# A change to a kernel

A Trainium2 kernel in Tile for eight cores. Each change is traced through the code before it is run; then its result is given, and at the end why.

## The inputs

From the reference program:

~~~python
D_MODEL = 1024
BATCH = 1
SEQ = 256
DEPTH = 1
DEC_BATCH = 1
DEC_SEQ = 1024
PAST_LEN = 128
H_RET = 4
DK_RET = 128
DV_RET = 128
RET_CHUNK = 128
H_HG = 4
DK_HG = 128
DV_HG = 128
HG_CHUNK = 64
N_EXPERTS = 16
CAPACITY_FACTOR = 2
D_EXPERT = 2048
ROPE_BASE = 10000.0
NORM_EPS = 1e-6
RET_QK = H_RET * DK_RET
RET_V = H_RET * DV_RET
HG_K = H_HG * DK_HG
HG_V = H_HG * DV_HG
COL_SIZES = [RET_QK, RET_QK, RET_V, RET_V, HG_K, HG_V, HG_K, HG_K, HG_V, D_MODEL, D_MODEL]
D_IN = int(sum(COL_SIZES))
kernel_name = "hybrid_bidir_retention_hgrn2_ec_moe"
_drawn_inputs = setup_float32
def setup_float32(seed: int = 0) -> dict:
    key = jax.random.key(0)
    ks = jax.random.split(key, 24)
    nrm = lambda k, shape, scale: jax.random.normal(k, shape, jnp.float32) * scale
    gain = lambda k, shape: 1.0 + 0.01 * jax.random.normal(k, shape, jnp.float32)
    L, D = DEPTH, D_MODEL
    return {
        "x_prompt": nrm(ks[0], (BATCH, SEQ, D), 1.0),
        "x_sample": nrm(ks[1], (DEC_BATCH, DEC_SEQ, D), 1.0),
        "c_prompt": nrm(ks[2], (BATCH, D), 1.0),
        "c_sample": nrm(ks[3], (DEC_BATCH, D), 1.0),
        "w_ada": nrm(ks[4], (L, D, 6 * D), 0.5 * D ** -0.5),
        "b_ada": nrm(ks[5], (L, 6 * D), 0.01),
        "g_pre1": gain(ks[6], (L, D)),
        "g_post1": gain(ks[7], (L, D)),
        "w_in": nrm(ks[8], (L, D, D_IN), D ** -0.5),
        "gn_ret": gain(ks[9], (L, RET_V)),
        "gn_hg": gain(ks[10], (L, HG_V)),
        "lb_logits": nrm(ks[11], (L + 1, HG_K), 0.5),
        "w_br_ret": nrm(ks[12], (L, RET_V, D), RET_V ** -0.5),
        "w_br_hg": nrm(ks[13], (L, HG_V, D), HG_V ** -0.5),
        "w_out": nrm(ks[14], (L, D, D), D ** -0.5),
        "g_pre2": gain(ks[15], (L, D)),
        "g_post2": gain(ks[16], (L, D)),
        "w_router": nrm(ks[17], (L, D, N_EXPERTS), D ** -0.5),
        "w_gate": nrm(ks[18], (L, N_EXPERTS, D, D_EXPERT), D ** -0.5),
        "w_up": nrm(ks[19], (L, N_EXPERTS, D, D_EXPERT), D ** -0.5),
        "w_down": nrm(ks[20], (L, N_EXPERTS, D_EXPERT, D), D_EXPERT ** -0.5),
    }
def setup_float32(seed=0):
    import zlib
    import numpy as np
    out = dict(_drawn_inputs(seed))
    spreads = {}
    factors = {'g_pre1': 2.843,
     'g_post1': 3.163,
     'gn_ret': 6.272,
     'gn_hg': 5.029,
     'g_pre2': 2.682,
     'g_post2': 8.0}
    for name, (base, spread) in spreads.items():
        noise = np.random.default_rng([zlib.crc32(name.encode()), seed]).standard_normal(out[name].shape)
        drawn = base * np.exp(spread * noise) if base else spread * noise
        out[name] = __import__('jax').numpy.asarray(drawn.astype(out[name].dtype))
    for name, factor in factors.items():
        out[name] = (out[name] * factor).astype(out[name].dtype)
    return out
def setup_inputs():
    return {k: jnp.asarray(v).astype(jnp.bfloat16) for k, v in setup_float32(0).items()}
~~~

## The kernel

This version passes the check below. Parts that the changes do not touch are left out, as marked.

~~~python
import numpy as np
from concourse import mybir, bass, tile
from concourse.kernels.custom_comms.mesh import tile_mesh_reducescatter_device
from concourse.kernels.custom_comms.operand import DstId, remote_transfer
from concourse.libnrt import (
    TRN2_NUM_CORES_PER_NODE,
    PhysicalAddress,
    get_dma_mask_from_physical,
    logical_to_physical_core_id,
)
F32 = mybir.dt.float32
BF = mybir.dt.bfloat16
F16 = mybir.dt.float16
I32 = mybir.dt.int32
I16 = mybir.dt.int16
A = mybir.AluOpType
AF = mybir.ActivationFunctionType
G8 = [list(range(8))]
EPS = 1e-6
NT = 1680
def input_shard_spec():
    e8 = (None, ("core_a", "core_b", "hbm"), None, None)
    return {
        "x_prompt": (None, "hbm", None),
        "x_sample": (None, "hbm", None),
        "w_gate": e8,
        "w_up": e8,
        "w_down": e8,
    }
def _tables():
    tab = np.zeros((8, 128, NT), np.float32)
    inv = 1.0 / (np.float32(10000.0) ** (np.arange(64, dtype=np.float32) / np.float32(64)))
    for pid in range(8):
# ... lines 34 to 37 left out
        T = tab[pid]
# ... lines 39 to 57 left out
    cst = np.zeros((128, 128 + 128 + 64 + 64 + 128 + 2), np.float32)
# ... lines 59 to 67 left out
    for g in range(8):
        R = 2 * (g % 4) + g // 4
# ... lines 70 to 85 left out
def kernel(tc, ins, outs):
# ... lines 87 to 95 left out
    V, S, PE, PO, SP = nc.vector, nc.scalar, nc.tensor, nc.gpsimd, nc.sync
    es = ExitStack()
    def ag(dst, src, pat):
        with tc.collective(replica_groups=G8, shared_outs=[dst], sems=1) as cc:
            inc = cc.remote_dma_broadcast_einops(dst, src, remote_sem=cc.sems[0], repeat=pat)
            cc.wait_inc(cc.sems[0], inc, acquire=[dst])
    def pair(dst, src):
        with tc.collective(replica_groups=G8, shared_outs=[dst], sems=2) as cc:
            passed = cc.remote_sem_update_broadcast(cc.sems[1]).ins
            for arm in tc.SwitchCoreId([mybir.EngineType.Pool], n=4 * TRN2_NUM_CORES_PER_NODE):
                _p2p(cc, arm, arm.logical ^ 1, [(src, dst, 8)])
            cc.wait_inc(cc.sems[0], 8, acquire=[dst])
            cc.wait_inc(cc.sems[1], passed.remote_sem_inc(), acquire=[dst])
    with es:
        per = es.enter_context(tc.tile_pool(name="per", bufs=1))
        ps = es.enter_context(tc.tile_pool(name="ps", bufs=1, space=bass.MemoryType.PSUM))
        w1s, mes, zes = ExitStack(), ExitStack(), ExitStack()
        w1 = w1s.enter_context(tc.tile_pool(name="w1", bufs=1, side="right"))
        wzp = zes.enter_context(tc.tile_pool(name="wzp", bufs=1, side="right"))
        fr = mes.enter_context(tc.tile_pool(name="fr", bufs=1))
        def pst(tag, bufs, shape=(128, 512), dt=F32):
            return ps.tile(list(shape), dt, name=tag, tag=tag, bufs=bufs)
        def psS(shape=(128, 512), dt=F32):
            return pst("s", 3, shape, dt)
        def psP(shape=(128, 512), dt=F32):
            return pst("p", 2, shape, dt)
        def mt(nme, shape=(128, 640), dt=F32, tag=None, bufs=1):
            return fr.tile(list(shape), dt, name=nme, tag=tag or nme, bufs=bufs)
# ... lines 124 to 131 left out
        cst = per.tile([128, 514], F32, name="cst")
        PO.dma_start(out=cst[:], in_=cstd[:, :])
        IDF, ONF = cst[:, 0:128], cst[:, 128:256]
# ... lines 135 to 145 left out
        slot = {"kr": 0, "vr": 1, "ih": 2, "ff": 3, "fb": 4, "qr": 5, "qh": 6, "gr": 7, "gh": 8}
        tab = mt("tab", (128, NT))
        def lw(*nms):
            for nme in nms:
                SP.dma_start(out=wh[:, :, slot[nme], :], in_=wiv[:, :, bass.ds(h * 128 + gcol[nme], 128)])
        lw("ff")
        wz = wzp.tile([128, 8, 2048], BF, name="wz")
        wbr = w1.tile([128, 2, 4, 1024], BF, name="wbr")
        wo = w1.tile([128, 8, 1024], BF, name="wo")
        wr = per.tile([128, 8, 16], BF, name="wr")
        IDB = per.tile([128, 128], BF, name="IDB")
        V.tensor_copy(out=IDB[:], in_=IDF)
        IDH = per.tile([128, 128], F16, name="IDH")
        V.tensor_copy(out=IDH[:], in_=IDF)
        ONB = per.tile([128, 128], BF, name="ONB")
        V.tensor_copy(out=ONB[:], in_=ONF)
        ONS = per.tile([128, 128], BF, name="ONS")
        V.tensor_scalar(out=ONS[:], in0=ONF, scalar1=1.0 / 1024, scalar2=None, op0=A.mult)
        eps = per.tile([128, 1], F32, name="eps")
# ... lines 165 to 167 left out
        vc = per.tile([128, 100], F32, name="vc")
        V.tensor_copy(out=vc[:], in_=pv[:])
# ... lines 170 to 172 left out
        V.tensor_scalar(out=cs[:], in0=cs[:], scalar1=0.5, scalar2=0.5, op0=A.mult, op1=A.add)
        V.tensor_tensor(out=cs[:], in0=cs[:], in1=vc[:, 0:16], op=A.mult)
        ch = mt("ch", (128, 8, 4), F16)
        csv = cs[:].rearrange("p (s k) -> p k s", s=2)
        V.tensor_copy(out=ch[:, :, 0:2], in_=csv)
        V.tensor_tensor(out=ch[:, :, 2:4], in0=csv, in1=ch[:, :, 0:2], op=A.subtract)
        lb = per.tile([128, 4], F32, name="lb")
        V.tensor_tensor(out=lb[:, 3:4], in0=vc[:, 98:99], in1=vc[:, 99:100], op=A.subtract)
        S.activation(out=lb[:, 0:1], in_=lb[:, 3:4], func=AF.Tanh, scale=0.5)
        V.tensor_scalar(out=lb[:, 1:2], in0=lb[:, 0:1], scalar1=-0.25, scalar2=0.25, op0=A.mult, op1=A.add)
        V.tensor_scalar(out=lb[:, 2:3], in0=lb[:, 0:1], scalar1=0.25, scalar2=-0.25, op0=A.mult, op1=A.add)
        V.tensor_scalar(out=lb[:, 3:4], in0=lb[:, 0:1], scalar1=0.25, scalar2=0.75, op0=A.mult, op1=A.add)
        FSC, NFSC, FBI = lb[:, 1:2], lb[:, 2:3], lb[:, 3:4]
        gq = per.tile([128, 2], F32, name="gq")
        V.tensor_scalar(out=gq[:], in0=vc[:, 96:98], scalar1=0.25, scalar2=None, op0=A.mult)
        mods = per.tile([128, 48, 2], F32, name="mods")
        def late_loads(pay):
            dep = pay[0:1, 0, 0:1]
            def ld(out, in_, corner):
                PO.tensor_copy(out=corner, in_=dep)
                SP.dma_start(out=out, in_=in_)
            def lwd(*nms):
                for nme in nms:
                    ld(wh[:, :, slot[nme], :], wiv[:, :, bass.ds(h * 128 + gcol[nme], 128)], wh[0:1, 0, slot[nme], 0:1])
            lwd("fb", "gr", "gh")
            ld(tab[:], tabd[bass.ds(pid, 1), :, :].rearrange("a p n -> (a p) n"), tab[0:1, 0:1])
            lwd("vr", "ih", "kr")
            ld(wa[:, :, 256:768], adv[:, :, bass.ds(pid * 512 + 2048, 512)], wa[0:1, 0, 256:257])
# ... lines 201 to 209 left out
        def modpart(c0, n, m0):
            pm = psP((128, n, 4))
            for j in range(n):
                for k in range(8):
# ... lines 214 to 216 left out
            V.tensor_copy(out=pml[:], in_=pm[:, :, 2:4])
            V.tensor_tensor(out=pay[:], in0=pm[:, :, 0:2], in1=pml[:], op=A.add)
            dst = mt(f"md{n}", (128, 8, n * 2))
            ag(dst[:], pay[:].rearrange("p a b -> p (a b)"), "R p f -> S p R f")
            if n == 2:
                late_loads(pay)
            def take():
                V.tensor_tensor(out=mods[:, m0:m0 + 8 * n, :], in0=dst[:].rearrange("p r (n s) -> p (r n) s", s=2),
                                in1=vc[:, 48 + m0:48 + m0 + 8 * n].unsqueeze(2).to_broadcast([128, 8 * n, 2]), op=A.add)
            return take
        modpart(0, 2, 0)()
        s1 = per.tile([128, 8, 2], F32, name="s1")
        b82 = lambda x: x.unsqueeze(2).to_broadcast([128, 8, 2])
        V.scalar_tensor_tensor(out=s1[:], in0=mods[:, 8:16, :], scalar=1.0, in1=b82(gpre1), op0=A.add, op1=A.mult)
        sh1 = mods[:, 0:8, :]
        ss = mt("ss", (128, 5))
# ... lines 233 to 239 left out
        def rstd_small(dst, src, scale, n):
            S.activation(out=dst, in_=src, func=AF.Sqrt, scale=scale, bias=eps[0:n, :])
            V.reciprocal(out=dst, in_=dst)
# ... lines 243 to 245 left out
        V.tensor_copy(out=rsh[:], in_=rs[:])
        rshf = mt("rshf", (128, 5))
        V.tensor_copy(out=rshf[:], in_=rsh[:])
        rsl = mt("rsl", (128, 5))
        V.tensor_tensor(out=rsl[:], in0=rs[:], in1=rshf[:], op=A.subtract)
        DG = mt("DG", (128, 5, 2, 128), F16, tag="PB")
# ... lines 252 to 257 left out
        for kk in range(2):
            pp = psP((128, 4, 128))
            for k4 in range(4):
                k = kk * 4 + k4
                for i in range(2):
                    PE.matmul(pp[:, k4, :], xt[:, 0, k * 128:k * 128 + 128], DG[:, 0, i, :], start=(i == 0), stop=(i == 1))
            for k4 in range(4):
                k = kk * 4 + k4
                V.tensor_scalar(out=h32[:, k, :], in0=pp[:, k4, :], scalar1=s1[:, k, 0:1], scalar2=sh1[:, k, 0:1], op0=A.mult, op1=A.add)
        V.tensor_copy(out=hT[:, :, 0:128], in_=h32[:])
        V.tensor_tensor(out=hl[:], in0=h32[:], in1=hT[:, :, 0:128], op=A.subtract)
        for k in range(8):
            pq = psS()
            for j in range(4):
                for i in range(2):
# ... lines 273 to 275 left out
            else:
                V.tensor_scalar(out=hT[:, k, 128:640], in0=pq[:], scalar1=s1[:, k, 1:2], scalar2=sh1[:, k, 1:2], op0=A.mult, op1=A.add)
        ho = w1.tile([128, 8, 160], F16, name="ho")
        hol = w1.tile([128, 8, 32], F16, name="hol")
        V.tensor_copy(out=ho[:, :, 0:32], in_=hT[:, :, bass.ds(h * 32, 32)])
        V.tensor_copy(out=ho[:, :, 32:160], in_=hT[:, :, bass.ds(h * 128 + 128, 128)])
        V.tensor_copy(out=hol[:], in_=hl[:, :, bass.ds(h * 32, 32)])
        sz = w1.tile([128, 8, 2, 128], F16, name="sz")
        szp = w1.tile([128, 8, 2, 32], F32, name="szp")
        def zproj(m):
            pz = psS((128, 2, 160))
            for br in range(2):
                c0 = br * 1024 + m * 128
                for k in range(8):
                    w = wz[:, k, c0:c0 + 128]
                    if k == 7:
                        PE.matmul(pz[:, br, 0:32], w, hol[:, k, :], start=False, stop=False)
                    PE.matmul(pz[:, br, :], w, ho[:, k, :], start=(k == 0), stop=(k == 7))
                    if k < 7:
                        PE.matmul(pz[:, br, 0:32], w, hol[:, k, :], start=False, stop=False)
            S.activation(out=sz[:, m], in_=pz[:, :, 32:160], func=AF.Tanh, scale=0.5)
            S.activation(out=szp[:, m], in_=pz[:, :, 0:32], func=AF.Tanh, scale=0.5)
        def proj(nme):
            a, b = psS(), psP((128, 128))
            i = slot[nme]
            for k in range(8):
                w = wh[:, k, i, :]
                PE.matmul(a[:], w, hT[:, k, 128:640], start=(k == 0), stop=(k == 7))
                PE.matmul(b[:], w, hT[:, k, 0:128], start=(k == 0), stop=False)
                PE.matmul(b[:], w, hl[:, k, :], start=False, stop=(k == 7))
            return a, b
        def rot(nme, tag):
            a, b = proj(nme)
            r = mt("r" + nme, tag=tag)
            sw = mt("sw" + nme, tag="sw")
            for (o, src) in ((0, b), (128, a)):
                n = src.shape[-1]
                S.activation(out=sw[0:64, o:o + n], in_=src[64:128, :], func=AF.Copy)
                S.activation(out=sw[64:128, o:o + n], in_=src[0:64, :], func=AF.Copy)
                V.tensor_tensor(out=r[:, o:o + n], in0=src[:], in1=tab[:, o:o + n], op=A.mult)
            PO.tensor_tensor(out=sw[:], in0=sw[:], in1=tab[:, 640:1280], op=A.mult)
            V.tensor_tensor(out=r[:], in0=r[:], in1=sw[:], op=A.add)
            return r
        PP = mt("PP", (128, 2, 641))
        V.memset(PP[:, :, 0:1], 0.0)
        K1, sig, SG = {}, {}, {}
        for nme, sl in (("ff", 1), ("fb", 0)):
# ... lines 323 to 326 left out
            kx = mt("k" + nme)
            PO.tensor_scalar(out=kx[:], in0=sg[:], scalar1=NFSC, scalar2=FSC, op0=A.mult, op1=A.add)
            K1[sl], sig[sl] = kx, sg
        for nme in ("gr", "gh"):
            a, b = proj(nme)
            sg = mt("sg" + nme)
            for (o, src) in ((0, b), (128, a)):
                n = src.shape[-1]
                S.activation(out=sg[:, o:o + n], in_=src[:], func=AF.Tanh, scale=0.5)
                V.scalar_tensor_tensor(out=sg[:, o:o + n], in0=sg[:, o:o + n], scalar=1.0, in1=src[:], op0=A.add, op1=A.mult)
            SG[nme] = sg
        for sl in (1, 0):
            S.activation(out=sig[sl][:], in_=sig[sl][:], func=AF.Ln, scale=FSC, bias=FBI)
            V.tensor_tensor_scan(out=PP[:, sl, 1:641], data0=ONF[:, 0:1].to_broadcast([128, 640]), data1=sig[sl][:],
                                 initial=0.0, op0=A.mult, op1=A.add)
        take2 = modpart(256, 4, 16)
        Vc = mt("Vc", (128, 5, 128))
        In = mt("In", (128, 5, 128))
        VT = mt("VT", (128, 2, 5, 256), tag="wa")
# ... lines 346 to 348 left out
        for j in range(5):
            pn = psS((128, 256))
            for k in range(8):
                w2 = wh[:, k, 1:3, :].rearrange("p a c -> p (a c)")
# ... lines 353 to 357 left out
        V.tensor_scalar(out=vm[:], in0=vm[:], scalar1=1.0 / 128, scalar2=None, op0=A.mult)
        V.tensor_tensor(out=Vc[:], in0=Vc[:], in1=vm[:].unsqueeze(2).to_broadcast([128, 5, 128]), op=A.subtract)
        V.tensor_scalar(out=Vf[:, :, 0:128], in0=Vc[:], scalar1=tab[:, 1672:1673], scalar2=None, op0=A.mult)
        V.tensor_scalar(out=Vf[:, :, 128:256], in0=Vc[:], scalar1=tab[:, 1673:1674], scalar2=None, op0=A.mult)
        kr = rot("kr", "kr")
        e1 = mt("e1", (128, 2, 10))
        e2 = mt("e2", (128, 2, 10))
        gg = mt("gg", (128, 2, 9))
        KH, QE = {}, {}
        for sl in (1, 0):
# ... lines 368 to 370 left out
            V.tensor_tensor(out=d[:].rearrange("p (c i) -> p c i", i=64),
                            in0=Pz[:, sl:sl + 640].rearrange("p (c i) -> p c i", i=64),
                            in1=mid.unsqueeze(2).to_broadcast([128, 10, 64]), op=A.subtract)
            dk = mt(f"dk{sl}")
            sgn = 1.0 if sl == 1 else -1.0
# ... lines 376 to 386 left out
        V.tensor_tensor(out=e1[:], in0=mid2, in1=PP[:, :, 0:640:64], op=A.subtract)
        V.tensor_tensor(out=e2[:], in0=PP[:, :, 64:641:64], in1=mid2, op=A.subtract)
        V.tensor_tensor(out=gg[:], in0=PP[:, :, 96:640:64], in1=PP[:, :, 32:576:64], op=A.subtract)
# ... lines 390 to 399 left out
        E = mt("E", (128, 2, 4, 128))
        KN = mt("KN", (128, 5, 128))
        for j in range(5):
            pk = psP((128, 128))
            PE.transpose(pk[:], kr[:, j * 128:j * 128 + 128], IDF)
            S.activation(out=KN[:, j, :], in_=pk[:], func=AF.Copy)
        Rf = mt("Rf", (128, 5, 128))
        Rb = mt("Rb", (128, 5, 128))
        for j in range(5):
            pk = psP((128, 256))
            PE.matmul(pk[:], KN[:, j, :], Vf[:, j, :], start=True, stop=True)
            S.activation(out=TB[:, j, :], in_=pk[:], func=AF.Copy)
        gC = tab[:, 1674:1675]
        V.tensor_copy(out=E[:, :, 0, :], in_=TB[:, 0, :].rearrange("p (a b) -> p a b", a=2))
        V.tensor_copy(out=Rf[:, 2, :], in_=TB[:, 1, 0:128])
        for j in (2, 3, 4):
            o = Rf[:, j + 1, :] if j < 4 else E[:, 0, 1, :]
            V.scalar_tensor_tensor(out=o, in0=Rf[:, j, :], scalar=gC, in1=TB[:, j, 0:128], op0=A.mult, op1=A.add)
        V.tensor_copy(out=Rb[:, 3, :], in_=TB[:, 4, 128:256])
        for j in (3, 2, 1):
            o = Rb[:, j - 1, :] if j > 1 else E[:, 1, 1, :]
            V.scalar_tensor_tensor(out=o, in0=Rb[:, j, :], scalar=gC, in1=TB[:, j, 128:256], op0=A.mult, op1=A.add)
        SS = mt("SS", (128, 2, 10, 128), tag="xt")
        kn = {}
        for sl in (1, 0):
            kn[sl] = mt(f"kn{sl}", (128, 5, 128))
            for j in range(5):
                pk = psP((128, 128))
                PE.transpose(pk[:], KH[sl][:, j * 128:j * 128 + 128], IDF)
                if j % 2:
                    V.tensor_copy(out=kn[sl][:, j, :], in_=pk[:])
                else:
                    S.activation(out=kn[sl][:, j, :], in_=pk[:], func=AF.Copy)
        TP = [psP((128, 2, 128)) for _ in range(2)]
        TS = {1: [pst("ys", 2, (128, 4, 128)) for _ in range(2)], 0: [psS((128, 4, 128)) for _ in range(2)]}
        tmat = lambda sl, c: TP[c][:, sl, :] if c < 2 else TS[sl][c % 2][:, c // 2 - 1, :]
        for c in range(10):
            r = slice(64 * (c % 2), 64 * (c % 2) + 64)
            for sl in (1, 0):
                c_ = c if sl == 1 else (1 - c if c < 2 else 11 - c)
                r = slice(64 * (c_ % 2), 64 * (c_ % 2) + 64)
                PE.matmul(tmat(sl, c_), kn[sl][r, c_ // 2, :], In[r, c_ // 2, :], start=True, stop=True)
        PH2 = mt("PH2", (128, 5, 64), tag="sigff")
        zz = mt("zz", (128, 32))
        V.memset(zz[:], 0.0)
        pf = pst("yp", 1, (128, 5, 64))
        pb = psP((128, 5, 64))
        def hscores(sl, po):
            for c in range(10):
                b0, n, c0 = 64 * (c % 2), c // 2, c * 64
                kh, qe = KH[sl], QE[sl]
                lo, hi = slice(c0, c0 + 32), slice(c0 + 32, c0 + 64)
                if sl == 1:
                    PE.matmul(po[b0:b0 + 64, n, 32:64], kh[:, c0:c0 + 64], qe[:, hi], start=True, stop=True)
                    PE.matmul(po[b0:b0 + 32, n, 0:32], kh[:, lo], qe[:, lo], start=True, stop=True)
                    PE.matmul(po[b0 + 32:b0 + 64, n, 0:32], kh[:, hi], zz[:], start=True, stop=True)
                else:
                    PE.matmul(po[b0:b0 + 64, n, 0:32], kh[:, c0:c0 + 64], qe[:, lo], start=True, stop=True)
                    PE.matmul(po[b0 + 32:b0 + 64, n, 32:64], kh[:, hi], qe[:, hi], start=True, stop=True)
                    PE.matmul(po[b0:b0 + 32, n, 32:64], kh[:, lo], zz[:], start=True, stop=True)
        hscores(1, pf)
        zproj(0)
        hscores(0, pb)
        zproj(1)
        zproj(2)
        st8 = {}
        for seg, cc_ in (("p", [0, 1]), ("s", list(range(2, 10)))):
            for n in range(len(cc_)):
                for sl in (1, 0):
                    c = cc_[n] if sl == 1 else cc_[-1 - n]
                    pk = tmat(sl, c)
                    U = mt(f"U{sl}", (128, 128), tag=f"U{sl}", bufs=2)
                    if n == 0:
                        V.tensor_copy(out=U[:], in_=pk)
                    else:
                        pc, pU = st8[sl]
                        gi = min(c, pc)
                        V.scalar_tensor_tensor(out=U[:], in0=pU[:], scalar=gg[:, sl, gi:gi + 1], in1=pk, op0=A.mult, op1=A.add)
                        S.activation(out=SS[:, sl, c, :], in_=pU[:], func=AF.Copy, scale=gg[:, sl, gi:gi + 1])
                    st8[sl] = (c, U)
                    if n == len(cc_) - 1:
                        ee = (e2 if sl == 1 else e1)[:, sl, c:c + 1]
                        V.tensor_scalar(out=E[:, 1 - sl, 2 + (seg == "s"), :], in0=U[:], scalar1=ee, scalar2=None, op0=A.mult)
        snd = mt("snd", (128, 512), tag="kn0")
        V.tensor_copy(out=snd[:], in_=E[:, bass.ds(t, 1), :, :].rearrange("p a b c -> p (a b c)"))
        Sin = mt("Sin", (128, 4, 128))
        pair(Sin[:].rearrange("p a b -> p (a b)"), snd[:])
        PB = mt("PB", (128, 5, 128))
        V.memset(PB[:], 0.0)
        mb = lambda o: cst[:, o:o + 64].unsqueeze(1).to_broadcast([128, 5, 64])
        V.tensor_tensor(out=PH2[:], in0=pb[:], in1=mb(320), op=A.mult)
        for b0 in (0, 64):
            bs = slice(b0, b0 + 64)
            V.tensor_tensor(out=PB[bs, :, bs], in0=pf[bs], in1=mb(256)[bs], op=A.mult)
            V.tensor_tensor(out=PB[bs, :, bs], in0=PB[bs, :, bs], in1=PH2[bs], op=A.add)
        PT = mt("PT", (128, 5, 128), tag="sw")
        pp = psS()
        pp0 = psP((128, 128))
        for j in range(5):
            o = pp0[:] if j == 0 else pp[:, (j - 1) * 128:j * 128]
            PE.matmul(o, kr[:, j * 128:j * 128 + 128], qr[:, j * 128:j * 128 + 128], start=True, stop=True)
        V.tensor_tensor(out=PT[:, 0, :], in0=pp0[:], in1=tab[:, 1280:1408], op=A.mult)
        V.tensor_tensor(out=PT[:, 1:5, :], in0=pp[:].rearrange("p (a b) -> p a b", a=4),
                        in1=tab[:, 1280:1408].unsqueeze(1).to_broadcast([128, 4, 128]), op=A.mult)
        zproj(3)
        zproj(4)
        QBF = mt("QBF", (128, 2, 640), tag="wa")
        QC = mt("QC", tag="KN")
        t5 = lambda o: tab[:, o:o + 128].unsqueeze(1).to_broadcast([128, 5, 128])
        v5 = lambda x: x.rearrange("p (a b) -> p a b", a=5)
        V.tensor_tensor(out=v5(QBF[:, 1, :]), in0=v5(qr[:]), in1=t5(1408), op=A.mult)
        V.tensor_tensor(out=v5(QBF[:, 0, :]), in0=v5(qr[:]), in1=t5(1536), op=A.mult)
        V.tensor_tensor(out=v5(QC[:]), in0=v5(QBF[:, bass.ds(t, 1), :].rearrange("p a b -> p (a b)")),
                        in1=tab[:, 1664:1669].unsqueeze(2).to_broadcast([128, 5, 128]), op=A.mult)
        QCH = mt("QCH", tag="kn1")
        PPf = PP[:].rearrange("p a b -> p (a b)")
        rf = mt("rf", (128, 2))
        V.tensor_copy(out=rf[:, 0:1], in_=PPf[:, bass.ds(t * 513 + 128, 1)])
        V.tensor_copy(out=rf[:, 1:2], in_=PPf[:, bass.ds(t * 129 + 640, 1)])
        V.tensor_scalar(out=rf[:], in0=rf[:], scalar1=tab[:, 1676:1677], scalar2=None, op0=A.mult)
        V.tensor_copy(out=QCH[:], in_=PPf[:, bass.ds(t * 642, 640)])
        S.activation(out=QCH[:, 0:128], in_=QCH[:, 0:128], func=AF.Exp, scale=tab[:, 1675:1676], bias=rf[:, 0:1])
        S.activation(out=QCH[:, 128:640], in_=QCH[:, 128:640], func=AF.Exp, scale=tab[:, 1675:1676], bias=rf[:, 1:2])
        V.tensor_tensor(out=QCH[:], in0=QCH[:], in1=qh[:], op=A.mult)
        xo = mt("xo", (128, 2, 1024), BF, tag="wh")
        SP.dma_start(out=xo[:, 0, :], in_=ins["x_sample"][0, bass.ds(h * 128, 128), :])
        SP.dma_start(out=xo[0:32, 1, :], in_=ins["x_prompt"][0, bass.ds(h * 32, 32), :])
        x1 = per.tile([128, 8, 160], F32, name="x1")
        pxs = psP((128, 8, 128), BF)
        pxp = psP((128, 8, 32), BF)
        for k in range(8):
            PE.transpose(pxs[:, k, :], xo[:, 0, k * 128:k * 128 + 128], IDB[:])
            PE.transpose(pxp[:, k, :], xo[0:32, 1, k * 128:k * 128 + 128], IDB[0:32, 0:32])
        S.activation(out=x1[:, :, 32:160], in_=pxs[:], func=AF.Copy)
        S.activation(out=x1[:, :, 0:32], in_=pxp[:], func=AF.Copy)
        take2()
        gp1 = per.tile([128, 8, 2], F32, name="gp1")
        V.tensor_tensor(out=gp1[:], in0=mods[:, 16:24, :], in1=b82(gpost1), op=A.mult)
        s2 = per.tile([128, 8, 2], F32, name="s2")
        V.scalar_tensor_tensor(out=s2[:], in0=mods[:, 32:40, :], scalar=1.0, in1=b82(gpre2), op0=A.add, op1=A.mult)
        gv = per.tile([128, 3, 8, 2], F16, name="gv")
        V.tensor_tensor(out=gv[:, 0], in0=mods[:, 40:48, :], in1=b82(gpost2), op=A.mult)
        V.tensor_copy(out=gv[:, 1], in_=mods[:, 24:32, :])
        V.tensor_tensor(out=gv[:, 2], in0=mods[:, 24:32, :], in1=gv[:, 1], op=A.subtract)
        wrs = per.tile([128, 2, 8, 16], F32, name="wrs")
        shw = per.tile([128, 2, 16], F32, name="shw")
        for s_ in range(2):
            V.scalar_tensor_tensor(out=wrs[:, 1 - s_], in0=wr[:], scalar=-1.0, in1=s2[:, :, s_:s_ + 1].to_broadcast([128, 8, 16]), op0=A.mult, op1=A.mult)
            px = psP((128, 16))
            for k in range(8):
                for i in (1, 2):
                    PE.matmul(px[:], gv[:, i, k, s_:s_ + 1].to_broadcast([128, 128]), wr[:, k, :], start=(k == 0 and i == 1), stop=(k == 7 and i == 2))
            V.tensor_scalar(out=shw[:, 1 - s_, :], in0=px[:], scalar1=-1.0, scalar2=None, op0=A.mult)
        yrs = pst("ys", 2)
        yhs = pst("ys", 2)
        yp = pst("yp", 1, (128, 256))
        yro = lambda j: yp[:, 0:128] if j == 0 else yrs[:, (j - 1) * 128:j * 128]
        yho = lambda j: yp[:, 128:256] if j == 0 else yhs[:, (j - 1) * 128:j * 128]
        for j in range(5):
            o, qs = yro(j), slice(j * 128, j * 128 + 128)
            PE.matmul(o, Vc[:, j, :], PT[:, j, :], start=True, stop=False)
            if j >= 2:
                PE.matmul(o, Rf[:, j, :], QBF[:, 1, qs], start=False, stop=False)
            if 1 <= j <= 3:
                PE.matmul(o, Rb[:, j, :], QBF[:, 0, qs], start=False, stop=False)
            PE.matmul(o, Sin[:, 0 if j == 0 else 1, :], QC[:, qs], start=False, stop=True)
        for n in range(5):
            o = yho(n)
            PE.matmul(o, In[:, n, :], PB[:, n, :], start=True, stop=False)
            for c in (2 * n, 2 * n + 1):
                qs = slice(c * 64, c * 64 + 64)
                oc = o[:, (c % 2) * 64:(c % 2) * 64 + 64]
                if c not in (0, 2):
                    PE.matmul(oc, SS[:, 1, c, :], QE[1][:, qs], start=False, stop=False)
                if c not in (1, 9):
                    PE.matmul(oc, SS[:, 0, c, :], QE[0][:, qs], start=False, stop=False)
            PE.matmul(o, Sin[:, 2 if n == 0 else 3, :], QCH[:, n * 128:n * 128 + 128], start=False, stop=True)
        yb = mt("yb", (128, 8, 384), F16, tag="wh")
        PO.memset(yb[:], 0.0)
        ybv = yb[:].rearrange("p (h t) f -> p t h f", t=2)[:, bass.ds(t, 1), :, :].rearrange("p a h f -> p (a h) f")
        RT = mt("RT", (128, 10))
        for m, (ys, po, nme) in enumerate(((yrs, 0, "gr"), (yhs, 128, "gh"))):
            sq = mt(f"sq{m}", (128, 640), BF, tag=("sigff", "sigfb")[m])
            S.activation(out=sq[:, 0:128], in_=yp[:, po:po + 128], func=AF.Square)
            S.activation(out=sq[:, 128:640], in_=ys[:], func=AF.Square)
            pr = psP((128, 5))
            for j in range(5):
                PE.matmul(pr[:, j:j + 1], sq[:, j * 128:j * 128 + 128], ONB[:, 0:1], start=True, stop=True)
            S.activation(out=RT[:, 5 * m:5 * m + 5], in_=pr[:], func=AF.Sqrt, scale=1.0 / 128, bias=eps[:])
            V.reciprocal(out=RT[:, 5 * m:5 * m + 5], in_=RT[:, 5 * m:5 * m + 5])
            sg = SG[nme]
            V.scalar_tensor_tensor(out=sg[:, 0:128], in0=sg[:, 0:128], scalar=gq[:, m:m + 1], in1=yp[:, po:po + 128], op0=A.mult, op1=A.mult)
            V.scalar_tensor_tensor(out=sg[:, 128:640], in0=sg[:, 128:640], scalar=gq[:, m:m + 1], in1=ys[:], op0=A.mult, op1=A.mult)
        for m, nme in enumerate(("gr", "gh")):
            pr = psS()
            pr0 = psP((128, 128))
            for j in range(5):
                o = pr0[:] if j == 0 else pr[:, (j - 1) * 128:j * 128]
                PE.matmul(o, RT[:, 5 * m + j:5 * m + j + 1].to_broadcast([128, 128]), IDF, start=True, stop=True)
            sg = SG[nme]
            h4 = lambda x: x.rearrange("p (h f) -> p h f", h=4)
            V.tensor_tensor(out=sg[:, 0:128], in0=sg[:, 0:128], in1=pr0[:], op=A.mult)
            yhi = mt(f"yhi{m}", (128, 128), F16, tag=f"U{m}", bufs=2)
            V.tensor_copy(out=yhi[:], in_=sg[:, 0:128])
            V.tensor_copy(out=ybv[:, :, m * 160:m * 160 + 32], in_=h4(yhi[:]))
            V.tensor_tensor(out=ybv[:, :, 320 + m * 32:352 + m * 32], in0=h4(sg[:, 0:128]), in1=h4(yhi[:]), op=A.subtract)
            V.tensor_tensor(out=ybv[:, :, m * 160 + 32:m * 160 + 160], in0=h4(sg[:, 128:640]), in1=h4(pr[:]), op=A.mult)
        yr = mt("yr", (128, 8, 384), F16, tag="xt")
        with tc.collective(replica_groups=G8, shared_outs=[yr[:]], sems=1) as cc:
            inc = cc.remote_dma_broadcast_einops(yr[:], yb[:], remote_sem=cc.sems[0], rearrange="R p S f -> S p R f")
            cc.wait_inc(cc.sems[0], inc, acquire=[yr[:]])
        for m in range(5, 8):
            zproj(m)
        zes.close()
        yop = w1s.enter_context(tc.tile_pool(name="yop", bufs=1, side="right"))
        yo = yop.tile([128, 4, 384], F16, name="yo")
        V.tensor_copy(out=yo[:], in_=yr[:].rearrange("p (h t) f -> p t h f", t=2)[:, bass.ds(t, 1), :, :].rearrange("p a h f -> p (a h) f"))
        mes.close()
        ma = es.enter_context(tc.tile_pool(name="ma", bufs=1))
        x1n = ma.tile([128, 2, 1024], F32, name="x1n")
        gp2n = ma.tile([128, 2, 1024], F16, name="gp2n")
        chunks = {}
        def load_chunk(pool, tag, e, kind, q, dep=None):
            tl = pool.tile([128, 4096], BF, name=f"{kind}{e}{q}", tag=tag, bufs=1)
            if dep is not None:
                PO.tensor_copy(out=tl[0:1, 0:1], in_=dep)
            if kind == "d":
                v = tl[:].rearrange("p (k c) -> p k c", k=4)
                src = ins["w_down"][0, e].rearrange("(k p) c -> p k c", p=128)[:, q * 4:q * 4 + 4, :]
            else:
                v = tl[:].rearrange("p (k c) -> p k c", k=8)
                src = ins["w_gate" if kind == "g" else "w_up"][0, e].rearrange("(k p) c -> p k c", p=128)[:, :, q * 512:q * 512 + 512]
            SP.dma_start(out=v, in_=src)
            chunks[(e, kind, q)] = v
        rp = es.enter_context(tc.tile_pool(name="rp", bufs=1))
        rid = rp.tile([128, 1280], F16, name="rid")
        S.dma_start(out=rid[:], in_=ridd[:, :].to_broadcast([128, 1280]))
        bes = ExitStack()
        bp = bes.enter_context(tc.tile_pool(name="bp", bufs=1))
# ... lines 639 to 641 left out
        mg = bp.tile([128, 8, 160], F16, name="mg")
        mgl = bp.tile([128, 8, 32], F16, name="mgl")
        mp = bp.tile([128, 8, 32], F32, name="mp")
        for m in range(8):
            pbk = psS((128, 2, 160))
            for br in range(2):
                for k in range(4):
# ... lines 649 to 654 left out
            gm = bp.tile([128, 2, 160], F32, name="gm", tag="gm", bufs=2)
            V.scalar_tensor_tensor(out=gm[:, :, 32:160], in0=sz[:, m], scalar=1.0, in1=pbk[:, :, 32:160], op0=A.add, op1=A.mult)
            V.scalar_tensor_tensor(out=gm[:, :, 0:32], in0=szp[:, m], scalar=1.0, in1=pbk[:, :, 0:32], op0=A.add, op1=A.mult)
            V.tensor_tensor(out=mg[:, m, :], in0=gm[:, 0, :], in1=gm[:, 1, :], op=A.add)
            PO.tensor_tensor(out=mp[:, m, :], in0=gm[:, 0, 0:32], in1=gm[:, 1, 0:32], op=A.add)
            PO.tensor_tensor(out=mgl[:, m, :], in0=mp[:, m, :], in1=mg[:, m, 0:32], op=A.subtract)
        def rows(i, dst, ss_=(0, 1)):
            for s_ in ss_:
                for k2 in range(2):
                    px = psS()
                    for k4 in range(4):
                        PE.matmul(px[:, k4 * 128:k4 * 128 + 128], gv[:, i, k2 * 4 + k4, s_:s_ + 1].to_broadcast([128, 128]), IDH[:], start=True, stop=True)
                    S.activation(out=dst[:, 1 - s_, k2 * 512:k2 * 512 + 512], in_=px[:], func=AF.Copy)
        zs = bp.tile([128, 8, 160], F32, name="zs")
        sq = bp.tile([128, 8, 160], BF, name="sq")
        pms = psP((128, 2))
        SEG = ((0, slice(0, 32)), (1, slice(32, 160)))
        for m in range(8):
            pz = psS((128, 160))
            for k in range(8):
                w = wo[:, k, m * 128:m * 128 + 128]
# ... lines 676 to 683 left out
        LH = (slice(32, 160), slice(0, 128))
# ... lines 685 to 687 left out
        sh2n = bp.tile([128, 2, 1024], F16, name="sh2n")
        w1s.close()
        r2p = es.enter_context(tc.tile_pool(name="r2p", bufs=1, side="right"))
        r1 = bp.tile([128, 2], F32, name="r1")
        S.activation(out=r1[:], in_=pms[:], func=AF.Sqrt, bias=eps[:])
        V.reciprocal(out=r1[:], in_=r1[:])
        rows(1, sh2n, (0,))
        pr1 = psP((128, 160))
        PE.matmul(pr1[:, 32:160], r1[:, 0:1].to_broadcast([128, 128]), IDF, start=True, stop=True)
        PE.matmul(pr1[:, 0:32], r1[0:32, 1:2].to_broadcast([32, 128]), cst[0:32, 0:32], start=True, stop=True)
        rows(1, sh2n, (1,))
        x1h = bp.tile([128, 8, 160], F16, name="x1h")
        pss = pst("ys", 2, (128, 2, 17))
        psl = pst("ys", 2, (128, 2, 16))
        for k4 in range(4):
            kk = slice(2 * k4, 2 * k4 + 2)
            V.tensor_tensor(out=zs[:, kk, :], in0=zs[:, kk, :], in1=pr1[:].unsqueeze(1).to_broadcast([128, 2, 160]), op=A.mult)
            V.tensor_tensor(out=x1[:, kk, :], in0=x1[:, kk, :], in1=zs[:, kk, :], op=A.add)
            S.activation(out=sq[:, kk, :], in_=x1[:, kk, :], func=AF.Square)
            for s_, c_ in SEG:
                n = c_.stop - c_.start
                PO.tensor_tensor(out=x1h[:, kk, c_], in0=x1[:, kk, c_], in1=s2[:, kk, s_:s_ + 1].to_broadcast([128, 2, n]), op=A.mult)
            for k in range(2 * k4, 2 * k4 + 2):
                for i in range(2):
                    PE.matmul((pss, psl)[i][:, i, 0:16], x1[:, k, LH[i]], wrs[:, i, k, :], start=(k == 0), stop=(k == 7))
        af = per.tile([128, 2, 16], F32, name="af")
        h2n = bp.tile([128, 2, 1056], I16, name="h2n")
        sm = bp.tile([128, 4, 2], F32, name="sm")
        lg = bp.tile([128, 2, 16], F32, name="lg")
        psq = psP((128, 2))
        for i in range(2):
            for k in range(8):
                PE.matmul(psq[:, i:i + 1], sq[:, k, LH[i]], ONS[:, 0:1], start=(k == 0), stop=(k == 7))
        r2, mnl, sme = (sm[:, q, :] for q in range(3))
        b16 = lambda x: x.unsqueeze(2).to_broadcast([128, 2, 16])
        S.activation(out=r2, in_=psq[:], func=AF.Sqrt, bias=eps[:])
        S.activation(out=sm[:, 3, 0:1], in_=eps[:], func=AF.Exp)
        V.reciprocal(out=r2, in_=r2)
        for i, p in enumerate((pss, psl)):
            V.scalar_tensor_tensor(out=lg[:, i, :], in0=p[:, i, 0:16], scalar=sm[:, 0, i:i + 1], in1=shw[:, i, :], op0=A.mult, op1=A.add)
        V.tensor_reduce(out=mnl, in_=lg[:], axis=mybir.AxisListType.X, op=A.min)
        V.tensor_tensor(out=lg[:], in0=lg[:], in1=b16(mnl), op=A.subtract)
        S.activation(out=lg[:], in_=lg[:], func=AF.Exp, scale=-1.0)
        S.activation(out=sm[:, 3, 0:1], in_=eps[:], func=AF.Silu)
        V.tensor_reduce(out=sme, in_=lg[:], axis=mybir.AxisListType.X, op=A.add)
        V.reciprocal(out=sme, in_=sme)
        V.tensor_tensor(out=af[:], in0=lg[:], in1=b16(sme), op=A.mult)
        afa = per.tile([128, 8, 32], F32, name="afa")
        ag(afa[:], af[:].rearrange("p a b -> p (a b)"), "R p f -> S p R f")
        hall = nc.dram_tensor("hall", [1024, 1056], I16)
        halp = nc.dram_tensor("halp", [256, 1056], I16)
        pn = [psS((128, 1024), F16) for _ in range(2)]
        def h2rows(i):
            s_, c_ = SEG[1 - i]
            n = c_.stop - c_.start
            V.scalar_tensor_tensor(out=h2n[0:n, i, 0:1024].bitcast(BF), in0=pn[i][0:n, :], scalar=sm[0:n, 0, i:i + 1], in1=sh2n[0:n, i, :], op0=A.mult, op1=A.add)
            V.tensor_copy(out=h2n[0:n, i, 1024:1056].bitcast(F32), in_=af[0:n, i, :])
        for i in range(2):
# ... lines 746 to 750 left out
        ams = rp.tile([128, 8, 2], F32, name="ams")
        amp = rp.tile([128, 2, 2], F32, name="amp")
        afv = afa[:].rearrange("p (h t) c -> p t h c", t=2)
        V.tensor_copy(out=ams[:].rearrange("p (t h) c -> p t h c", t=2), in_=afv[:, :, :, bass.ds(pid * 2, 2)])
# ... lines 755 to 761 left out
        for q in range(2):
            load_chunk(r2p, f"r{q}", 0, "d", q, ams[0:1, 0, 0:1].bitcast(BF)[:, 0:1])
        IOT, IOT32 = cst[:, 512:513], cst[:, 513:514]
        junk = rp.tile([128, 1024], BF, name="junk")
        cnt = rp.tile([128, 8], F32, name="cnt")
        cnh = rp.tile([128, 8], F16, name="cnh")
        TID = rp.tile([128, 128], F32, name="TID")
        V.tensor_scalar(out=TID[:], in0=cst[:, 384:512], scalar1=1e-37, scalar2=None, op0=A.mult)
        PTs = [rp.tile([128, 1024], BF, name=f"PTs{j}") for j in range(2)]
        PTp = rp.tile([64, 256], BF, name="PTp")
        idx = rp.tile([128, 2, 3], F32, name="idx")
        idi = rp.tile([128, 2, 2], I32, name="idi")
        gat = rp.tile([128, 2, 2], F32, name="gat")
        xe = []
        def rank(j):
            row = rp.tile([128, 1280], F32, name="row", tag="row", bufs=1)
            pr = psS((128, 256))
            for g in range(2):
                PE.matmul(pr[:, g * 128:g * 128 + 128], amp[:, g, j:j + 1].to_broadcast([128, 128]), IDF, start=True, stop=True)
            S.activation(out=row[:, 1024:1280], in_=pr[:], func=AF.Copy)
            for half in range(2):
                pr = psS()
                for g4 in range(4):
                    PE.matmul(pr[:, g4 * 128:g4 * 128 + 128], ams[:, half * 4 + g4, j:j + 1].to_broadcast([128, 128]), IDF, start=True, stop=True)
                S.activation(out=row[:, half * 512:half * 512 + 512], in_=pr[:], func=AF.Copy)
            yield "rows"
            rk0, rk1 = pst("ys", 2), pst("ys", 2)
            rkp = psP((128, 256))
            def ranks(nt, a, o, c0_, blk):
                def close(g, cmp):
                    w = (nt - g) * 128
                    if g < nt - 1:
                        S.activation(out=junk[:, 128:w], in_=cmp[:, 128:w], func=AF.Identity, scale=-1.0, bias=ONF[:, 0:1], accum_out=cnt[:, c0_ + g:c0_ + g + 1])
                    for b0 in range(g // 4 * 4, nt, 4):
                        b, e = max(b0, g), min(b0 + 4, nt)
                        PE.matmul(blk(b, e), ONB[:], cmp[:, (b - g) * 128:(e - g) * 128], start=(g == 0), stop=False)
                prev = None
                for g in range(nt):
# ... lines 800 to 802 left out
                    prev = cmp = rp.tile([128, 1024], BF, name="cmp", tag="cmp", bufs=3)
# ... lines 804 to 812 left out
                for g in range(nt - 1):
                    PE.matmul(blk(g, g + 1), cnh[:, c0_ + g:c0_ + g + 1].to_broadcast([128, 128]), IDH[:], start=False, stop=(g % 4 == 3 or g == nt - 2))
            pj = slice(32 * j, 32 * j + 32)
            jkk = rp.tile([128, 512], F32, name="jkk", tag="jkk", bufs=1)
            xg = rp.tile([128, 1056], I16, name=f"xg{j}", tag="xg", bufs=1)
            xgp = rp.tile([32, 1056], I16, name=f"xgp{j}", tag="xgp", bufs=1)
            pg = ranks(2, amp, 1024, 0, lambda b, e: rkp[:, b * 128:e * 128])
            sg = ranks(8, ams, 0, 1, lambda b, e: (rk0, rk1)[b // 4][:, b % 4 * 128:b % 4 * 128 + (e - b) * 128])
            for it in (pg, pg, sg, pg, sg, pg, sg):
                next(it)
# ... lines 823 to 831 left out
            for q, rk in ((0, rk0), (1, rk1)):
                V.scalar_tensor_tensor(out=jkk[:], in0=rk[:], scalar=IOT, in1=rid[:, q * 512:q * 512 + 512], op0=A.is_equal, op1=A.mult, accum_out=idx[:, j, q:q + 1])
                yield
            V.tensor_tensor(out=idi[:, j, 0:1], in0=idx[:, j, 0:1], in1=idx[:, j, 1:2], op=A.add)
            PO.indirect_dma_start(xg[:], None, hall[:, :], bass.IndirectOffsetOnAxis(ap=idi[:, j, 0:1], axis=0))
            for q, rk in ((0, rk0), (1, rk1)):
# ... lines 838 to 841 left out
            if j == 1:
                yield
                yield
            px = psS((128, 8, 128), BF)
            pq = psP((128, 8, 32), BF)
            for k in range(8):
                PE.transpose(pq[:, k, :], xgp[:, k * 128:k * 128 + 128].bitcast(BF), IDB[0:32, 0:32])
            for k in range(8):
                PE.transpose(px[:, k, :], xg[:, k * 128:k * 128 + 128].bitcast(BF), IDB[:])
            xe_ = rp.tile([128, 8, 160], BF, name=f"xe{j}")
# ... lines 852 to 878 left out
        mo = es.enter_context(tc.tile_pool(name="mo", bufs=1))
# ... lines 880 to 888 left out
        yes = [mo.tile([128, 1024], BF, name=f"yes{j}") for j in range(2)]
        yep = mo.tile([64, 1024], BF, name="yep")
        act = mo.tile([128, 16, 160], BF, name="act")
        yT = mo.tile([128, 8, 160], BF, name="yT")
        CH = ((0, 512), (512, 256), (768, 256))
        xch = []
        fin = {}
        def combine(dh):
# ... lines 897 to 909 left out
            for q in range(ns):
                pc = pst("ys", 2, (128, nb, dn))
                for b in range(nb):
                    R = q * nb + b
# ... lines 914 to 926 left out
        r3 = mo.tile([128, 2, 4], F32, name="rms3")
        rr = mo.tile([128, 2], F32, name="rr")
        jf = mo.tile([128, 2, 1024], F32, name="jf")
        jq = mo.tile([128, 512], BF, name="jq")
        def finish(a, i, n):
            ds_ = slice(a * 512, a * 512 + 512)
            V.scalar_tensor_tensor(out=fo[a][0:n, i, :], in0=jf[0:n, i, ds_], scalar=rr[0:n, i:i + 1], in1=x1n[0:n, i, ds_], op0=A.mult, op1=A.add)
# ... lines 934 to 948 left out
        def down(j, m):
            pd = psS((128, 160))
            for f in range(16):
                PE.matmul(pd[:], chunks[(j, "d", f // 4)][:, f % 4, m * 128:m * 128 + 128], act[:, f, :], start=(f == 0), stop=(f == 15))
            S.activation(out=yT[:, m, :], in_=pd[:], func=AF.Copy)
        def natural(j, dh):
            d0, dn = CH[dh]
            nm, ds_ = dn // 128, slice(d0, d0 + dn)
            pj = slice(32 * j, 32 * j + 32)
            pt = psS((128, dn), BF)
            pt2 = psS((64, dn), BF)
            for m in range(nm):
                PE.transpose(pt2[pj, m * 128:m * 128 + 128], yT[:, d0 // 128 + m, 128:160], IDB[:])
            for m in range(nm):
                PE.transpose(pt[:, m * 128:m * 128 + 128], yT[:, d0 // 128 + m, 0:128], IDB[:])
            V.tensor_scalar(out=yep[pj, ds_], in0=pt2[pj, :], scalar1=gat[pj, j, 1:2], scalar2=None, op0=A.mult)
            V.tensor_scalar(out=yes[j][:, ds_], in0=pt[:], scalar1=gat[:, j, 0:1], scalar2=None, op0=A.mult)
        V.memset(r3[:], 0.0)
        for j in range(2):
# ... lines 968 to 970 left out
            for f in range(16):
# ... lines 972 to 976 left out
                sl_ = mo.tile([128, 160], F32, name="sl", tag="sl", bufs=2)
# ... lines 978 to 989 left out
        fs = [ma.tile([128, 8, 512], BF, name=f"fs{a}", tag=f"c{a}", bufs=1) for a in range(2)]
        fp = [ma.tile([32, 8, 512], BF, name=f"fp{a}", tag=f"c{2 + a}", bufs=1) for a in range(2)]
        for x in fs + fp:
            PO.memset(x[:], 0.0)
        xt = [(r2p if i < 6 else mo).tile([(128, 32)[i % 2], 8 if i < 4 else 16, 512 if i < 4 else 256], BF, name=f"xt{i}", tag=f"r{i}", bufs=1) for i in range(8)]
# ... lines 995 to 1011 left out
        fo = [ma.tile([128, 2, 512], BF, name=f"fo{a}", tag=f"c{4 + a}", bufs=1) for a in range(2)]
        V.tensor_tensor(out=r3[:, :, 3], in0=r3[:, :, 0], in1=r3[:, :, 1], op=A.add)
        V.tensor_scalar(out=r3[:, :, 3], in0=r3[:, :, 3], scalar1=1.0 / 1024, scalar2=EPS, op0=A.mult, op1=A.add)
# ... lines 1015 to 1031 left out
~~~

## The check

Each version is built for the chip and then run in the instruction-level simulator with its race detector on. The run must end, and the outputs must be finite and agree with the reference within bounds. A version can fail by a data race, a semaphore race, a deadlock, NaN or inf, wrong values, a read of memory that it has not written, or a refusal by the build. The simulator fills memory that was never written with NaN and refuses most reads of bytes that still belong to an earlier tile. Tile gives a tile its slot at its first write; tiles of one tag take their slots in the order in which the code first writes them, while other ready work may be reordered; a deadlock over slots is found when the kernel is built.

## Change 1, to the kernel above

~~~diff
--- before.py
+++ after.py
@@ -440,11 +440,10 @@
                 r = slice(64 * (c_ % 2), 64 * (c_ % 2) + 64)
                 PE.matmul(tmat(sl, c_), kn[sl][r, c_ // 2, :], In[r, c_ // 2, :], start=True, stop=True)
         PH2 = mt("PH2", (128, 5, 64), tag="sigff")
-        zz = mt("zz", (128, 32))
-        V.memset(zz[:], 0.0)
         pf = pst("yp", 1, (128, 5, 64))
-        pb = psP((128, 5, 64))
+        pb = psS((128, 5, 64))
         def hscores(sl, po):
+            V.memset(po[:], 0.0)
             for c in range(10):
                 b0, n, c0 = 64 * (c % 2), c // 2, c * 64
                 kh, qe = KH[sl], QE[sl]
@@ -452,16 +451,11 @@
                 if sl == 1:
                     PE.matmul(po[b0:b0 + 64, n, 32:64], kh[:, c0:c0 + 64], qe[:, hi], start=True, stop=True)
                     PE.matmul(po[b0:b0 + 32, n, 0:32], kh[:, lo], qe[:, lo], start=True, stop=True)
-                    PE.matmul(po[b0 + 32:b0 + 64, n, 0:32], kh[:, hi], zz[:], start=True, stop=True)
                 else:
                     PE.matmul(po[b0:b0 + 64, n, 0:32], kh[:, c0:c0 + 64], qe[:, lo], start=True, stop=True)
                     PE.matmul(po[b0 + 32:b0 + 64, n, 32:64], kh[:, hi], qe[:, hi], start=True, stop=True)
-                    PE.matmul(po[b0:b0 + 32, n, 32:64], kh[:, lo], zz[:], start=True, stop=True)
         hscores(1, pf)
-        zproj(0)
         hscores(0, pb)
-        zproj(1)
-        zproj(2)
         st8 = {}
         for seg, cc_ in (("p", [0, 1]), ("s", list(range(2, 10)))):
             for n in range(len(cc_)):
@@ -484,25 +478,14 @@
         V.tensor_copy(out=snd[:], in_=E[:, bass.ds(t, 1), :, :].rearrange("p a b c -> p (a b c)"))
         Sin = mt("Sin", (128, 4, 128))
         pair(Sin[:].rearrange("p a b -> p (a b)"), snd[:])
-        PB = mt("PB", (128, 5, 128))
-        V.memset(PB[:], 0.0)
-        mb = lambda o: cst[:, o:o + 64].unsqueeze(1).to_broadcast([128, 5, 64])
-        V.tensor_tensor(out=PH2[:], in0=pb[:], in1=mb(320), op=A.mult)
-        for b0 in (0, 64):
-            bs = slice(b0, b0 + 64)
-            V.tensor_tensor(out=PB[bs, :, bs], in0=pf[bs], in1=mb(256)[bs], op=A.mult)
-            V.tensor_tensor(out=PB[bs, :, bs], in0=PB[bs, :, bs], in1=PH2[bs], op=A.add)
-        PT = mt("PT", (128, 5, 128), tag="sw")
         pp = psS()
         pp0 = psP((128, 128))
         for j in range(5):
             o = pp0[:] if j == 0 else pp[:, (j - 1) * 128:j * 128]
             PE.matmul(o, kr[:, j * 128:j * 128 + 128], qr[:, j * 128:j * 128 + 128], start=True, stop=True)
-        V.tensor_tensor(out=PT[:, 0, :], in0=pp0[:], in1=tab[:, 1280:1408], op=A.mult)
-        V.tensor_tensor(out=PT[:, 1:5, :], in0=pp[:].rearrange("p (a b) -> p a b", a=4),
-                        in1=tab[:, 1280:1408].unsqueeze(1).to_broadcast([128, 4, 128]), op=A.mult)
-        zproj(3)
-        zproj(4)
+        zproj(0)
+        zproj(1)
+        zproj(2)
         QBF = mt("QBF", (128, 2, 640), tag="wa")
         QC = mt("QC", tag="KN")
         t5 = lambda o: tab[:, o:o + 128].unsqueeze(1).to_broadcast([128, 5, 128])
@@ -521,6 +504,18 @@
         S.activation(out=QCH[:, 0:128], in_=QCH[:, 0:128], func=AF.Exp, scale=tab[:, 1675:1676], bias=rf[:, 0:1])
         S.activation(out=QCH[:, 128:640], in_=QCH[:, 128:640], func=AF.Exp, scale=tab[:, 1675:1676], bias=rf[:, 1:2])
         V.tensor_tensor(out=QCH[:], in0=QCH[:], in1=qh[:], op=A.mult)
+        PT = mt("PT", (128, 5, 128), tag="sw")
+        V.tensor_tensor(out=PT[:, 0, :], in0=pp0[:], in1=tab[:, 1280:1408], op=A.mult)
+        V.tensor_tensor(out=PT[:, 1:5, :], in0=pp[:].rearrange("p (a b) -> p a b", a=4),
+                        in1=tab[:, 1280:1408].unsqueeze(1).to_broadcast([128, 4, 128]), op=A.mult)
+        PB = mt("PB", (128, 5, 128))
+        V.memset(PB[:], 0.0)
+        mb = lambda o: cst[:, o:o + 64].unsqueeze(1).to_broadcast([128, 5, 64])
+        V.tensor_tensor(out=PH2[:], in0=pb[:], in1=mb(320), op=A.mult)
+        for b0 in (0, 64):
+            bs = slice(b0, b0 + 64)
+            V.tensor_tensor(out=PB[bs, :, bs], in0=pf[bs], in1=mb(256)[bs], op=A.mult)
+            V.tensor_tensor(out=PB[bs, :, bs], in0=PB[bs, :, bs], in1=PH2[bs], op=A.add)
         xo = mt("xo", (128, 2, 1024), BF, tag="wh")
         SP.dma_start(out=xo[:, 0, :], in_=ins["x_sample"][0, bass.ds(h * 128, 128), :])
         SP.dma_start(out=xo[0:32, 1, :], in_=ins["x_prompt"][0, bass.ds(h * 32, 32), :])
@@ -608,7 +603,7 @@
         with tc.collective(replica_groups=G8, shared_outs=[yr[:]], sems=1) as cc:
             inc = cc.remote_dma_broadcast_einops(yr[:], yb[:], remote_sem=cc.sems[0], rearrange="R p S f -> S p R f")
             cc.wait_inc(cc.sems[0], inc, acquire=[yr[:]])
-        for m in range(5, 8):
+        for m in range(3, 8):
             zproj(m)
         zes.close()
         yop = w1s.enter_context(tc.tile_pool(name="yop", bufs=1, side="right"))
~~~

### Trace

1. The diff, hunk by hunk.
 - Scores: `zz` and its memset go; `pb` moves from tag "p" (2 slots) to tag "s" (3 slots). `hscores` gains `V.memset(po[:], 0.0)` and loses the two `zz` matmuls. `zproj(0..2)` leave this place.
 - After `pair`: the `PB` block, `PT` and its two products, and `zproj(3)`, `zproj(4)` go; `zproj(0..2)` now follow the `pp`/`pp0` matmuls.
 - After `QCH`: `PT`, then `PB`, `PH2` and the masked sums come in.
 - After the `yr` collective: `zproj` runs for 3..7 instead of 5..7.

2. Does the memset cover what the removed matmuls wrote? For sl=1, c=0: b0=0, n=0. One matmul writes partitions 0:64, columns 32:64; the next writes 0:32, columns 0:32. Partitions 32:64, columns 0:32 stay with the memset's 0. At c=5: b0=64, n=2, and the hole is 96:128, columns 0:32 of block 2. At c=9: b0=64, n=4, likewise. For sl=0 the hole is b0:b0+32, columns 32:64. The memset spans all 128 partitions and 5×64 fp32, 1280 bytes, inside one 2 KiB bank. Every byte that `PH2` and `PB` read from `pb` and `pf` has a writer.

3. Can a later `start=True` matmul destroy those zeros? Each one clears written-bits over the bank and the quadrants it touches. The Trainium skill's PSUM page states that only bits are cleared and unwritten bytes keep their data, readable by VectorE. All score matmuls are single, `start=True, stop=True`, so none adds to the memset value or to a neighbour. The clearing of bits hurts nothing, as no accumulation spans two of them.

4. Is the memset legal and ordered? VectorE may write PSUM with a 4-byte dtype, and `po` is F32. The same page warns of collisions by bank × quadrant; memset and matmuls touch the same tile, and Tile derives the write-after-write dependency from the tile accesses. Matmul against the later V reads is covered in the same way. `zz` has no other printed reader.

5. Slots of "s". First writes in order: `TS[0][0]`, `TS[0][1]`, `pb` (by the memset), `pp`, pz0, pz1, pz2. The first three fill three slots; earlier "s" tiles have readers that precede them in the code. `pp` needs a `TS[0]` slot, released by the scan's reads of `tmat(0, c)`. Those need only matmuls and `gg`, not `pp`. pz0 takes the other `TS[0]` slot.

6. Can pz1 be stuck? `pb` and `pp` remain live until `PH2` and `PT`, written later. S runs the Tanh of pz0..pz2 before the Exp of `QCH`, and V multiplies `QCH` before `PT` in the code. If pz1 had to have `pb`'s slot under strict program order, this would close: pz1 → PH2 → QCH product → Exp → Tanh of pz2 → pz1. However, slots come from a free pool. pz0's two Tanh reads release its own slot without any of V's later work, so pz1 and then pz2 use that one slot. The cycle needs a fixed rotation, which the pool is not. The loss is overlap only.

7. Slots of "p". `TP` holds two until the "p" segment scan reads chunks 0 and 1. `pb` no longer waits there. `pp0` comes next, then `pxs`, `pxp`. `pxp` may need `pp0`'s slot, released by the `PT` product, which precedes `pxs` in the code and depends on `pp0` and `tab` only. It closes. "yp": `pf` is read by the moved `PB` sums, still ahead of the later `yp` tile's first write.

8. SBUF tags of the moved block. `PT` uses "sw"; between old and new place only "wa", "KN", "kn1" and `rf` are allocated. "PB" has its earlier tile `DG` only. `PH2` on "sigff" is first written before `sq0`. `PT` and `PB` have their first reads at the `yro`/`yho` matmuls, after the new place. `mb` and `bs` have no printed use in between.

9. `zproj` coverage: 0..2 plus 3..7 is 0..7, each once. `wz` is still open until `zes.close()` after m=7, and `sz`/`szp` are read only in the `mg` loop. Between them `psS` is used by `pr` and released by V. The wz load is in left-out `late_loads` or nearby lines; later use only relaxes it.

10. Weighing. No fault survived. The riskiest new access is V's read of the hole in `pf`/`pb`, zeroed by V and then beside bit-clearing matmuls; `V.memset(po[:], 0.0)` closes it. Second is the single cycling "s" slot during `zproj(0..2)`. The forecast is a pass.

Verdict before the run: it passes the check (chance of passing: 85 in 100).

### Result

The version passed the check.

## Why change 1 passed

A near version deadlocked:

~~~text
concourse.bass_interp.DeadlockException: Deadlock detected!
Tile p_863 (needed by I-885, InstMemset from kernel.py::446) is waiting for a slot of tag 'p' (without tag= or offset=, a tile's tag is its name) of pool 'ps' (bufs=2); all of that tag's slots are held by p_835, p_836.
If the tiles on a line above must be live at the same time, raise bufs= for their tag or give some of them another tag.
Core 0, ins I-886, InstMatmult from kernel.py::455 deadlocked waiting for instruction I-885, InstMemset from kernel.py::446 to complete in instruction I-886
[cut]
~~~

From that version to this one:

~~~diff
--- before.py
+++ after.py
@@ -442,5 +442,5 @@
         PH2 = mt("PH2", (128, 5, 64), tag="sigff")
         pf = pst("yp", 1, (128, 5, 64))
-        pb = psP((128, 5, 64))
+        pb = psS((128, 5, 64))
         def hscores(sl, po):
             V.memset(po[:], 0.0)
~~~

The change makes VectorE the first writer of `pb`, through `V.memset(po[:], 0.0)`. The place that could break is the slot this memset must get, and `pb = psS((128, 5, 64))` keeps it right. Tag "s" has three slots. `TS[0]` takes two, and the printed readers of earlier "s" tiles stand before the memset in the code, so a third slot comes free without later VectorE work.

The near version differs only in `pb = psP((128, 5, 64))`. Its message says the memset I-885 waits for a slot of 'p', both held by p_835 and p_836; these are the two `TP` tiles, the last two of that tag that the code writes before `pb`. `TP` is released by the scan's reads, `V.tensor_copy(out=U[:], in_=pk)` and the `V.scalar_tensor_tensor` with `in1=pk`, which follow the memset on the same engine. The memset waits for reads queued behind it, and the matmul I-886 waits for the memset.

In the original kernel `pb` was also `psP`, but a TensorE matmul wrote it first, so TensorE waited while VectorE went on and read `TP`.

The rule comes from the code and the message: where an engine issues its instructions in the order written, a tile's first writer must not need a slot whose releasing reads come later on that writer's own engine.

The trace in hindsight. Two steps have a slip that does not touch the verdict. Step 5 lists `TS[0][0]` as first written before `TS[0][1]`, but for sl=0 the loop's c=2 gives `c_` = 9, so `TS[0][1]` is written first; the two still take two slots ahead of `pb`. Step 8 puts the first read of `PB` at the `yho` matmuls, but the moved sum with `in0=PB[bs, :, bs]` already reads it inside the moved block. Step 5 decided it: `TS[0][0]`, `TS[0][1]`, "`pb` (by the memset)" fill three slots, and only `pp` and later tiles need one that the scan releases. Step 7 adds that "`pb` no longer waits there". Neither says that on "p" the memset would stand ahead of VectorE's own reads of `TP`, and step 10 ranks the zeroed hole as riskiest, so the main risk was closed without being named.

The pass settles step 6's doubt about one "s" slot serving `zproj(0..2)`, and for the simulator only that the bytes of step 3's hole can be read and are finite, not that they kept their zeros. Step 9's place for the `wz` load is a guess over left-out lines. Nothing was run on a chip.

To carry over. When a memset on another engine becomes the first writer of a slot-limited PSUM tile, check whether the reads that release that tag's slots come later on that same engine.
